# A change to a kernel

A Trainium2 kernel in Tile. Each change is traced through the code before it is run; then its result is given, and at the end why.

## The inputs

From the reference program:

~~~python
D_MODEL = 1024
BATCH = 1
SEQ = 256
DEPTH = 2
DEC_BATCH = 8
DEC_SEQ = 1
PAST_LEN = 256
PAGE_SIZE = 128
HEAD_DIM = 64
MIX_WIDTH = D_MODEL
A_HEADS = (MIX_WIDTH // 2) // HEAD_DIM
A_WIDTH = A_HEADS * HEAD_DIM
B_WIDTH = MIX_WIDTH - A_WIDTH
B_GROUPS = 4
B_GROUP_DIM = B_WIDTH // B_GROUPS
CHUNK = 128
MOBA_BLOCK = 256
MOBA_TOPK = 3
ROPE_THETA = 500000.0
ROPE_DIMS = HEAD_DIM // 4
C_HEADS = (MIX_WIDTH // 2) // HEAD_DIM
C_WIDTH = C_HEADS * HEAD_DIM
D_WIDTH = MIX_WIDTH - C_WIDTH
POOL_WINDOWS = (2, 4, 8, 16)
POOL_GROUPS = len(POOL_WINDOWS)
POOL_GROUP_DIM = D_WIDTH // POOL_GROUPS
POOL_STATE = max(POOL_WINDOWS) - 1
Q_BLOCK = 128
D_FF = ((8 * D_MODEL // 3 + 255) // 256) * 256
CONV_W = 3
EPS = 1e-6
kernel_name = "moba_gmlp_stickbreaking_pool_convffn_step"
~~~

The reference program's inputs, by name, type and shape:

~~~text
x_prompt: float32 [1, 256, 1024]
x_sample: float32 [8, 1, 1024]
cache_l0_kv: float32 [20, 128, 2, 8, 64]
cache_l1_kv: float32 [20, 128, 2, 8, 64]
page_table: int32 [8, 2]
state_l1_pool: float32 [8, 15, 512]
state_ffn_conv: float32 [2, 8, 2, 2816]
l0_norm: float32 [1024]
l0_w_in: float32 [1024, 2560]
l0_sgu_gain: float32 [512]
l0_sgu_w: float32 [4, 128, 128]
l0_sgu_b: float32 [4, 128]
l0_w_out: float32 [1024, 1024]
l1_norm: float32 [1024]
l1_w_in: float32 [1024, 2048]
l1_pool_w: float32 [4, 128, 128]
l1_pool_scale: float32 [512]
l1_w_out: float32 [1024, 1024]
ffn_norm: float32 [2, 1024]
ffn_w_gate: float32 [2, 1024, 2816]
ffn_w_up: float32 [2, 1024, 2816]
ffn_conv_w: float32 [2, 3, 2816]
ffn_conv_b: float32 [2, 2816]
ffn_w_down: float32 [2, 2816, 1024]
final_norm: float32 [1024]
~~~

## The kernel

This version passes the check below.

~~~python
from contextlib import ExitStack
import numpy as np
import concourse.bass as bass
import concourse.tile as tile
from concourse import mybir
from concourse._compat import with_exitstack
F32 = mybir.dt.float32
F32R = mybir.dt.float32r
BF16 = mybir.dt.bfloat16
I32 = mybir.dt.int32
AF = mybir.ActivationFunctionType
ALU = mybir.AluOpType
AX = mybir.AxisListType
PSUM = bass.MemoryType.PSUM
P = 128
D = 1024
KD = D // P
SEQ = 256
NS = 8
T = SEQ + NS
HD = 64
NH = 8
PAST = 256
PAGE = 128
NPG = PAST // PAGE
NPHYS = 20
DFF = 2816
NF = DFF // P
EPS = 1e-6
MMB = 4
KQ = 5
WARM = 18
TH = T // 2
NEG = -1e30
SCALE = HD ** -0.5
POOLW = (2, 4, 8, 16)
NST = 15
def _split_order(ms, ks, group):
    half = len(ks) // 2
    out = []
    head, rest = ms[:group], ms[group:]
    for part in (ks[:half], ks[half:]):
        for m in head:
            out += [(m, k) for k in part]
    for m in rest:
        out += [(m, k) for k in ks]
    return out
def _phases():
    k8 = list(range(KD))
    in0 = [(n, t) for n in ("bv", "q", "k", "bu", "v") for t in range(4)]
    q0 = [(m, k) for k in range(KQ) for m in in0[:4]] + [(m, k) for m in in0[:4] for k in range(KQ, KD)]
    in1 = [(n, t) for n in ("u", "q", "k", "v") for t in range(4)]
    m8 = [("o", t) for t in range(8)]
    kb = [4, 5, 6, 7, 0, 1, 2, 3]
    ff = [(n, j) for j in range(NF) for n in ("g", "u")]
    kf = list(range(NF))
    ph = []
    for l, ins in enumerate((in0, in1)):
        ph.append((f"in{l}", _split_order(ins, k8, 4) if l else q0 + [(m, k) for m in in0[4:] for k in k8]))
        ph.append((f"out{l}", _split_order(m8, kb, 4)))
        ph.append((f"ff{l}", _split_order(ff, k8, 4)))
        ph.append((f"dn{l}", [(m, k) for m in m8 for k in kf]))
    return ph
_PHASES = _phases()
_NB = sum(len(o) for _, o in _PHASES)
C8 = 6
_CHUNKS = [8] * C8 + [16] * ((_NB - 8 * C8) // 16)
assert sum(_CHUNKS) == _NB
_COLS = {"in0": {"q": 0, "k": 4, "v": 8, "bu": 12, "bv": 16}, "in1": {"q": 0, "k": 4, "v": 8, "u": 12}}
def _pack_weights(w_in0, w_out0, w_in1, w_out1, gate, up, down):
    def blocks(w):
        kt, mt = w.shape[0] // P, w.shape[1] // P
        return w.reshape(kt, P, mt, P).transpose(2, 0, 1, 3).reshape(mt * kt, P, P), kt
    mats = {"in0": w_in0, "out0": w_out0, "in1": w_in1, "out1": w_out1}
    for l in range(2):
        mats[f"g{l}"], mats[f"u{l}"], mats[f"dn{l}"] = gate[l], up[l], down[l]
    base, kts, parts, n = {}, {}, [], 0
    for name, w in mats.items():
        b, kts[name] = blocks(w)
        base[name] = n
        parts.append(b)
        n += b.shape[0]
    allb = np.concatenate(parts)
    idx = []
    for ph, order in _PHASES:
        for (n_, t), k in order:
            if ph in _COLS:
                name, m = ph, _COLS[ph][n_] + t
            elif ph.startswith("ff"):
                name, m = n_ + ph[2], t
            else:
                name, m = ph, t
            idx.append(base[name] + m * kts[name] + k)
    out, o = [], 0
    for c in _CHUNKS:
        out.append(allb[np.array(idx[o:o + c])].transpose(1, 0, 2).reshape(-1))
        o += c
    return out
_FIRST = [((0, 2), (0, 1)), ((2, 4), (1, 2)), ((4, 8), (2, 3)), ((8, 12), (3, 4)), ((12, 16), (4, 5)), ((0, 0), (5, 8))]
def _first_cols(i):
    (b, e), (m, n) = _FIRST[i]
    return (KD if i == 0 else 0), (e - b) * P, (n - m) * T
def _pack_first(gain, x, chunks):
    w = np.concatenate([c.reshape(P, -1) for c in chunks[:2]], 1)
    rows = []
    for i, ((b, e), (m, n)) in enumerate(_FIRST):
        rows.append(np.concatenate(([gain] if i == 0 else []) + [w[:, b * P:e * P], x[:, m:n].reshape(P, -1)], 1).reshape(-1))
    return np.concatenate(rows)
_VEC = {}
def _vec_layout():
    o = 0
    for n, w in (("n1", 8), ("f0", 8), ("f1", 8), ("fin", 8), ("sg", 4), ("ps", 4),
                 ("cw", 2 * 3 * NF), ("cb", 2 * NF), ("w00", 4), ("b00", 4)):
        _VEC[n] = (o, w)
        o += w
    return o
_NVEC = _vec_layout()
_CST = {}
def _consts():
    f = np.float32
    parts = []
    def add(name, a):
        full = np.zeros((P, a.shape[1]), f)
        full[: a.shape[0]] = a
        _CST[name] = (sum(x.shape[1] for x in parts), a.shape[1])
        parts.append(full)
    half = 8
    inv = (f(500000.0) ** (-(np.arange(half, dtype=f) * f(2.0) / f(16)))).astype(f)
    pos = np.concatenate([np.arange(SEQ), np.full(NS, PAST)]).astype(f)
    ang = (pos[None, :] * inv[:, None]).astype(f)
    c, s = np.cos(ang.astype(np.float64)).astype(f), np.sin(ang.astype(np.float64)).astype(f)
    C, S = np.ones((P, T), f), np.zeros((P, T), f)
    for b in (0, 64):
        C[b:b + 8], C[b + 8:b + 16] = c, c
        S[b:b + 8], S[b + 8:b + 16] = -s, s
    r = np.arange(P)
    global _ROPE, _EDGE
    _EDGE = np.zeros((P, 384), f)
    _EDGE[r[1:], r[1:]], _EDGE[r, 2 * P + r] = 1, 1
    _ROPE = np.ascontiguousarray(np.concatenate([C, S], 1))
    add("ident", np.eye(P, dtype=f))
    add("m0", np.where(r[None, :] > r[:, None], f(NEG), f(0)).astype(f))
    g32, h32 = r // 32, r % 32
    used = (h32 < 2 * NS)[:, None]
    ts = np.arange(4 * NS)[None, :]
    add("sm", (used & (g32[:, None] == ts // NS) & (h32[:, None] // 2 == ts % NS)).astype(f))
    add("hs", (used & (h32[:, None] % 2 == r[None, :] // HD)).astype(f))
    add("icnt", np.concatenate([np.tile((f(1) / np.minimum(np.arange(16) + 1, w).astype(f))[None, :], (P, 1)) for w in POOLW], 1))
    return np.ascontiguousarray(np.concatenate(parts, 1))
_CST_ARR = _consts()
_INS = [
    ("w", ((_NB - 16) * P * P,)), ("xw", (P * (KD + 16 * P + KD * T),)), ("x", (P, KD * T)), ("vec", (P, _NVEC)), ("cst", _CST_ARR.shape), ("rope", (P, 2 * T)), ("edge", (P, 384)),
    ("kt0", (NPHYS, P, 512)), ("vp0", (NPHYS, P, 512)), ("kt1", (NPHYS, P, 512)), ("vp1", (NPHYS, P, 512)),
    ("cstate", (P, 2 * NF * 2 * NS)), ("pstate", (P, 4 * NS * 16)),
    ("sguw", (P, 512)), ("sgub", (P, 512)), ("poolw", (P, 512)),
]
_OUTS = [
    ("y", (2, P, KD, TH)), ("k0", (P, 4, T)), ("v0", (P, 4, T)), ("bvn", (P, 4, NS)),
    ("k1", (P, 4, T)), ("v1", (P, 4, T)), ("poolp", (P, 4, NST)), ("pools", (P, 4, NS, 16)),
    ("cv0", (P, NF, 10)), ("cv1", (P, NF, 10)), ("cs0", (P, NF, NS)), ("cs1", (P, NF, NS)),
]
@with_exitstack
def tile_decoder_step(ctx: ExitStack, tc: tile.TileContext, a):
    nc = tc.nc
    v, s, g = nc.vector, nc.scalar, nc.gpsimd
    fixed = [False]
    class TensorE:
        @staticmethod
        def keep(i):
            return tc.keep_in_program_order(i) if fixed[0] else i
        def matmul(self, *x, **k):
            return self.keep(nc.tensor.matmul(*x, **k))
        def transpose(self, *x, **k):
            return self.keep(nc.tensor.transpose(*x, **k))
    pe = TensorE()
    con = ctx.enter_context(tc.tile_pool(name="con", bufs=1))
    rawp = ctx.enter_context(tc.tile_pool(name="rawp", bufs=3))
    wsp = ctx.enter_context(tc.tile_pool(name="wsp", bufs=4))
    up = ctx.enter_context(tc.tile_pool(name="up", bufs=24))
    pp = ctx.enter_context(tc.tile_pool(name="pp", bufs=4))
    sm = ctx.enter_context(tc.tile_pool(name="sm", bufs=3))
    psm = ctx.enter_context(tc.tile_pool(name="psm", bufs=MMB, space=PSUM))
    psa = ctx.enter_context(tc.tile_pool(name="psa", bufs=8 - MMB, space=PSUM))
    def f4(name, shape=(P, 4, T), dt=F32):
        return up.tile(list(shape), dt, tag="u", name=name)
    def mv(name):
        return [f4(f"{name}_{x}", dt=F32R) for x in "hl"]
    def hl(tiles, k):
        return tiles[k // 4][0][:, k % 4, :], tiles[k // 4][1][:, k % 4, :]
    def at(name):
        return psa.tile([P, 512], F32, tag="at", name=name)
    X = con.tile([P, KD, T], F32, name="X")
    VEC = con.tile([P, _NVEC], F32, name="VEC")
    CST = con.tile([P, _CST_ARR.shape[1]], F32, name="CST")
    PT = con.tile([1, NS * NPG], I32, name="PT")
    CSTATE = con.tile([P, 2, 2, NF, NS], F32, name="CSTATE")
    C0 = con.tile([P, 2, NF, NS], F32, name="C0")
    PALL = con.tile([P, 4, NS, 16], F32, name="PALL")
    def mmb(name):
        return psm.tile([P, 512], F32, tag="mm", name=name)
    def vec(n):
        o, w = _VEC[n]
        return VEC[:, o:o + w]
    def cst(n):
        o, w = _CST[n]
        return CST[:, o:o + w]
    chunk_of, off = {}, 0
    coff = []
    for ci, c in enumerate(_CHUNKS):
        coff.append(off)
        for t in range(off // 8, (off + c) // 8):
            chunk_of[t] = ci
        off += c
    NT = _NB // 8
    raws, splits = {}, {}
    def late(dst, src):
        tc.keep_in_program_order(nc.sync.dma_start(dst, src))
    def wtiles(tt):
        return [wsp.tile([P, 8 * P], F32R, tag=f"w{x}", name=f"w{x}{tt}") for x in "hl"]
    def raw(ci):
        if ci not in raws:
            n = _CHUNKS[ci] * P
            r = f4(f"raw{ci}", (P, n)) if ci < C8 else rawp.tile([P, n], F32, tag="raw", name=f"raw{ci}")
            o = (coff[ci] - 16) * P * P
            raws[ci] = r
            late(r, a["w"][o:o + P * n].rearrange("(p f) -> p f", p=P))
        return raws[ci]
    LOOK = 3
    pos = [0]
    R0 = []
    def split(t):
        for tt in range(len(splits), min(t + (2 if t == 3 else LOOK), NT - 1) + 1):
            ci = chunk_of[tt]
            for c in range(ci, min(ci + 3, len(_CHUNKS))):
                raw(c)
            o = (tt * 8 - coff[ci]) * P
            src = raws[ci][:, o:o + 8 * P]
            h, l = splits[tt] = wtiles(tt)
            i = s.activation(h, src, AF.Copy)
            if R0 and tt < 8:
                behind(i, last[0])
            i = v.tensor_tensor(l, src, h.bitcast(F32), ALU.subtract)
            if tt == 5:
                behind(i, summed)
        return splits[t]
    spare = (32, 40)
    def run(order, rhs, evac, hooks=None):
        hooks = sorted((hooks or {}).items())
        n = 0
        seen, left, ps = {}, {}, {}
        for m, k in order:
            left[m] = left.get(m, 0) + 1
        for m, k in order:
            i = pos[0]
            pos[0] += 1
            h, l = split(i // 8)
            c = (i % 8) * P
            if m not in ps:
                ps[m] = at(f"mm{i}") if i in spare else psm.tile([P, 512], F32, tag="mm", name=f"mm{i}")
                first = True
            else:
                first = False
            left[m] -= 1
            o = ps[m][:, :T]
            xh, xl = rhs(m, k)
            pe.matmul(o, h[:, c:c + P], xh, start=first, stop=False)
            pe.matmul(o, h[:, c:c + P], xl, start=False, stop=False)
            if i == 0:
                busy(128)
            pe.matmul(o, l[:, c:c + P], xh, start=False, stop=left[m] == 0)
            if left[m] == 0:
                evac(m, o)
            n += 1
            while hooks and n >= round(8 * (hooks[0][0] + 1)):
                for f in hooks.pop(0)[1]:
                    f()
    orders = dict(_PHASES)
    regs = []
    def page_regs(n):
        for i in range(len(regs), len(regs) + n):
            regs.append(nc.sync.value_load(PT[0:1, i:i + 1], min_val=0, max_val=NPHYS - 1))
    CS = f4("ropecs", (P, 2, T))
    first, o = [], 0
    for i in range(len(_FIRST)):
        g_, w_, x_ = _first_cols(i)
        n = g_ + w_ + x_
        r = f4(f"xw{i}", (P, n))
        tc.keep_in_program_order((s if i in (1, 3) else nc.sync).dma_start(r, a["xw"][o:o + P * n].rearrange("(p f) -> p f", p=P)))
        o += P * n
        first.append((r[:, :g_], r[:, g_:g_ + w_], r[:, g_ + w_:].rearrange("p (m t) -> p m t", t=T)))
        if i == 4:
            raw(2)
    tc.keep_in_program_order(s.dma_start(PT, a["pt"]))
    for c in (3, 4):
        raw(c)
        page_regs(2)
    late(CS, a["rope"].rearrange("p (c t) -> p c t", c=2))
    raw(5)
    raw(6)
    page_regs(4)
    late(CST, a["cst"])
    page_regs(8)
    GAIN = first[0][0]
    xin = [x[:, i, :] for _, _, x in first for i in range(x.shape[1])]
    tc.keep_in_program_order(s.preload_act_table_set("natural_log_exp_and_others"))
    warm = con.tile([P, 256], BF16, name="warm")
    tc.keep_in_program_order(v.memset(warm, 1.0))
    pw = at("warm")
    def busy(n):
        tc.keep_in_program_order(pe.matmul(pw[:, :n], warm[:, :P], warm[:, :n], start=True, stop=True))
    for i in range(WARM):
        busy(256)
    ident = cst("ident")
    ones = con.tile([P, P], F32, name="ones")
    v.memset(ones, 1.0)
    onesr = con.tile([P, P], F32R, name="onesr")
    v.tensor_copy(onesr, ones)
    epst = con.tile([P, 1], F32, name="epst")
    v.memset(epst, EPS)
    def operand_tile(dst, m, src, gain, pin=False):
        h, l = dst[0][:, m % 4, :], dst[1][:, m % 4, :]
        i = s.activation(h, src, AF.Copy, scale=gain)
        j = v.scalar_tensor_tensor(l, src, gain, h.bitcast(F32), ALU.mult, ALU.subtract)
        if pin:
            tc.keep_in_program_order(i)
            tc.keep_in_program_order(j)
    class Norm:
        def __init__(self, name):
            self.name, self.acc = name, None
        def add(self, m):
            q = sm.tile([P, T], F32, tag="sq", name=f"sq_{self.name}{m}")
            s.activation(q, X[:, m, :], AF.Square)
            if self.acc is None:
                self.acc = q
            elif m == 1:
                n = sm.tile([P, T], F32, tag="acc", name=f"acc_{self.name}", bufs=2)
                g.tensor_tensor(n, self.acc, q, ALU.add)
                self.acc = n
            else:
                g.tensor_tensor(self.acc, self.acc, q, ALU.add)
        def split(self):
            self.hl = [sm.tile([P, T], F32R, tag=f"n{x}", name=f"n{x}_{self.name}", bufs=1) for x in "hl"]
            halves(*self.hl, self.acc)
        def finish(self):
            return rstd_of(self.hl, 1.0 / D, self.name, w=onesr)
    def rstd_of(parts, scale, name, pin=False, bank=None, w=None):
        p = (bank or at)(f"ns_{name}")
        for i, x in enumerate(parts):
            mm = pe.matmul(p[:, :T], ones if w is None else w, x, start=i == 0, stop=i == len(parts) - 1)
            if pin:
                tc.keep_in_program_order(mm)
        R = sm.tile([P, T], F32, tag="R", name=f"R_{name}", bufs=2)
        s.activation(R, p[:, :T], AF.Ln, bias=epst, scale=scale)
        last[0] = s.activation(R, R, AF.Exp, scale=-0.5)
        return R
    last = [None]
    def behind(i, j):
        tc.add_manual_dep(i.ins, j.ins.name, mybir.DependencyInfo(mybir.DependencyClass.NoSync, mybir.DependencyReason.DATA), reason="order")
    def halves(h, l, src):
        s.activation(h, src, AF.Copy)
        v.tensor_tensor(l, src, h.bitcast(F32), ALU.subtract)
    def page_list(cache, name):
        tiles, todo = [], []
        def load(i):
            if i % NPG == 0:
                tiles.append(f4(f"{name}_{i}", (P, NPG, 512)))
            late(tiles[i // NPG][:, i % NPG, :], cache[bass.ds(regs[i], 1), :, :].rearrange("o p f -> (o p) f"))
        return tiles, [lambda i=i: load(i) for i in range(NS * NPG)]
    def drip_of(todo, n):
        def f():
            for _ in range(min(n, len(todo))):
                todo.pop(0)()
        return f
    def sample_z(name):
        qz = f4(f"qz_{name}", (P, 4, NS, 32))
        g.memset(qz, 0.0)
        return qz
    def sample_q(qz, q4, copy):
        flat = qz.rearrange("p t s c -> p t (s c)")
        for c in range(2):
            b = 64 * c
            copy(flat[b:b + 64, :, c::34], q4[b:b + 64, :, SEQ:T])
        return qz
    def sample_score(ps, qz, kt, seqs):
        for sq in seqs:
            for t in range(4):
                pe.matmul(ps[32 * t:32 * t + 32, :PAST].rearrange("p (g k) -> p g k", g=NPG), qz[:, t, sq, :],
                          kt[sq][:, :, t * P:(t + 1) * P], start=sq == 0, stop=sq == NS - 1, skip_group_check=True)
    def to_pz(src, fn):
        for pg in range(NPG):
            w = src[:, pg * P:(pg + 1) * P].rearrange("p (t x) -> p t x", x=32)[:, :, :2 * NS].rearrange("p t (s c) -> p t s c", c=2)
            for gr in range(2):
                s.activation(PZ[:, pg, 4 * gr:4 * gr + 4, gr * NH:gr * NH + NH].rearrange("p s (t c) -> p t s c", c=2), w[:, :, 4 * gr:4 * gr + 4, :], fn)
    def sample_av(st, pz, vtiles, gr, name):
        if gr == 0:
            st["pv"] = at(f"pv_{name}")
        pv = st["pv"]
        for pg in range(NPG):
            for j in range(4):
                sq = 4 * gr + j
                pe.matmul(pv[32 * j:32 * j + 32, :], pz[:, pg, sq, :], vtiles[sq][:, pg, :],
                          start=gr == 0 and pg == 0, stop=gr == 1 and pg == NPG - 1, skip_group_check=True)
        if gr == 1:
            s.activation(st["msk"], pv, AF.Copy)
    def sample_av_of(st, pz, vtiles, gr, name):
        return lambda: sample_av(st, pz, vtiles, gr, name)
    def sample_out(msk, name):
        po = at(f"po_{name}")
        for t in range(4):
            pe.transpose(po[:, 126 * t:126 * t + P], msk[:, t * P:(t + 1) * P], ident)
        return [(64 * c, 4 * gr, po[64 * c:64 * c + 64, 8 * gr + c::32].rearrange("p (t s) -> p t s", s=4)) for gr in range(2) for c in range(2)]
    PZ = con.tile([P, NPG, NS, 32], F32, name="PZ")
    g.memset(PZ, 0.0)
    qz0 = sample_z("l0")
    def v_pair(vt, src, t, name, bank=None):
        p = (bank or at)(f"vtp_{name}{t}")
        for kb in range(2):
            pe.transpose(p[:, kb * P:(kb + 1) * P], src[:, kb * P:(kb + 1) * P], ident)
        s.activation(vt[:, :, t * P:(t + 1) * P], p[:, :2 * P].rearrange("p (b d) -> p b d", b=2), AF.Copy)
    def av(pav, vt, w, h):
        o = pav[64 * (h % 2):64 * (h % 2) + 64, :SEQ]
        pe.matmul(o, vt[:, 0, h * HD:(h + 1) * HD], w[:, :SEQ], start=True, stop=False)
        pe.matmul(o[:, P:], vt[:, 1, h * HD:(h + 1) * HD], w[:, SEQ:], start=False, stop=True)
    def gelu_set():
        tc.keep_in_program_order(s.preload_act_table_set("gelu_apprx_tanh_and_others"))
    def sigmoid_set():
        tc.keep_in_program_order(s.preload_act_table_set("sigmoid_and_others"))
    def lnexp():
        tc.keep_in_program_order(s.preload_act_table_set("natural_log_exp_and_others"))
    class Hooks(dict):
        def at(self, n, f, *args):
            self.setdefault(n, []).append(lambda: f(*args))
    def conv_prep(l):
        cw = vec("cw")
        w = lambda i: cw[:, (l * 3 + i) * NF:(l * 3 + i + 1) * NF].unsqueeze(2).to_broadcast([P, NF, NS])
        t = sm.tile([P, NF, NS], F32, tag="cprep", name=f"cprep{l}", bufs=1)
        g.tensor_tensor(C0[:, l], CSTATE[:, l, 0], w(0), ALU.mult)
        g.tensor_tensor(t, CSTATE[:, l, 1], w(1), ALU.mult)
        g.tensor_tensor(C0[:, l], C0[:, l], t, ALU.add)
        nc.sync.dma_start(a[f"cs{l}"], CSTATE[:, l, 1])
    def ffn(l, xg, nrm, down_evac, hooks=None):
        cw, cb = vec("cw"), vec("cb")
        wc = lambda i, j: cw[:, (l * 3 + i) * NF + j:(l * 3 + i) * NF + j + 1]
        cvo = sm.tile([P, NF, 10], F32, tag="cvo", name=f"cvo{l}", bufs=1)
        act = [mv(f"a{l}_{i}") for i in range((NF + 3) // 4)]
        half = {}
        R = None
        nrm.split()
        def norm():
            nonlocal R
            R = nrm.finish()
            gelu_set()
        def evac(m, o):
            n, j = m
            if n == "g":
                wk = f4(f"wk{l}_{j}", (P, 2, T))
                C = wk[:, 0, :]
                G = wk[:, 1, :]
                v.tensor_tensor(G, o, R, ALU.mult)
                s.activation(C, G, AF.Identity, scale=wc(2, j), bias=cb[:, l * NF + j:l * NF + j + 1])
                v.scalar_tensor_tensor(C[:, 1:SEQ], G[:, 0:SEQ - 1], wc(1, j), C[:, 1:SEQ], ALU.mult, ALU.add)
                v.scalar_tensor_tensor(C[:, 2:SEQ], G[:, 0:SEQ - 2], wc(0, j), C[:, 2:SEQ], ALU.mult, ALU.add)
                v.tensor_tensor(C[:, SEQ:T], C[:, SEQ:T], C0[:, l, j, :], ALU.add)
                s.activation(cvo[:, j, :], G[:, SEQ - 2:T], AF.Copy)
                s.activation(C, C, AF.Gelu_apprx_tanh)
                half[j] = wk
            else:
                wk = half.pop(j)
                C, A = wk[:, 0, :], wk[:, 1, :]
                v.tensor_tensor(A, o, R, ALU.mult)
                g.tensor_tensor(A, A, C, ALU.mult)
                halves(*hl(act, j), A)
        hk = Hooks()
        hk.at(16 / 8 - 1, norm)
        run(orders[f"ff{l}"], pick(xg), evac, hk)
        nc.sync.dma_start(a[f"cv{l}"], cvo)
        lnexp()
        run(orders[f"dn{l}"], lambda m, k: hl(act, k), down_evac, hooks)
    def residual(gain, name):
        xg = [mv(f"xg_{name}{i}") for i in range(2)]
        nrm = Norm(name)
        def evac(m, o):
            m = m[1]
            v.tensor_tensor(X[:, m, :], X[:, m, :], o, ALU.add)
            operand_tile(xg[m // 4], m, X[:, m, :], gain[:, m:m + 1])
            nrm.add(m)
        return xg, nrm, evac
    def final():
        nrm = Norm("fin")
        gain = vec("fin")
        halves_ = [slice(0, TH), slice(TH, T)]
        sq = sm.tile([P, T], F32, tag="R", name="sq_last", bufs=2)
        keep = tc.keep_in_program_order
        def evac(m, o):
            m = m[1]
            if m < KD - 1:
                v.tensor_tensor(X[:, m, :], X[:, m, :], o, ALU.add)
                nrm.add(m)
                s.activation(X[:, m, :], X[:, m, :], AF.Copy, scale=gain[:, m:m + 1])
                return
            for c in halves_:
                keep(v.tensor_tensor(X[:, m, c], X[:, m, c], o[:, c], ALU.add))
                keep(s.activation(sq[:, c], X[:, m, c], AF.Square))
        def rest():
            p = at("ns_fin")
            R = sm.tile([P, T], F32, tag="R", name="R_fin", bufs=2)
            keep(pe.matmul(p[:, :T], ones, nrm.acc, start=True, stop=False, skip_group_check=True))
            for c in halves_:
                keep(pe.matmul(p[:, c], ones, sq[:, c], start=False, stop=True, skip_group_check=True))
            def rstd(c):
                keep(s.activation(R[:, c], p[:, c], AF.Ln, bias=epst, scale=1.0 / D))
                keep(s.activation(R[:, c], R[:, c], AF.Exp, scale=-0.5))
            for c in halves_:
                rstd(c)
            for i, c in enumerate(halves_):
                Y = f4(f"y{i}", (P, KD, TH))
                cuts = ((0, 4), (4, 8)) if i == 0 else ((0, 4), (4, 6), (6, 8))
                for n, (m, e) in enumerate(cuts):
                    w = min(e, KD - 1)
                    keep(v.tensor_tensor(Y[:, m:w, :], X[:, m:w, c], R[:, c].unsqueeze(1).to_broadcast([P, w - m, TH]), ALU.mult))
                    if e == KD:
                        keep(v.scalar_tensor_tensor(Y[:, w, :], X[:, w, c], gain[:, w:w + 1], R[:, c], ALU.mult, ALU.mult))
                    (s if n % 2 else nc.sync).dma_start(a["y"][i][:, m:e, :], Y[:, m:e, :])
        return evac, rest
    def pick(xg):
        return lambda m, k: hl(xg, k)
    def sub(ph, names):
        return [(m, k) for m, k in orders[ph] if m[0] in names]
    xg = [mv(f"xg_0{i}") for i in range(2)]
    for tt in range(2):
        splits[tt] = wtiles(tt)
    def part(i, eng):
        (b, e), _ = _FIRST[i]
        h, l = [w[:, (b % 8) * P:(b % 8) * P + (e - b) * P] for w in splits[b // 8]]
        src = first[i][1]
        tc.keep_in_program_order(s.activation(h, src, AF.Copy) if eng is s else v.tensor_copy(h, src))
        return lambda: tc.keep_in_program_order(v.tensor_tensor(l, src, h.bitcast(F32), ALU.subtract))
    def whole(tt):
        h, l = splits[tt] = wtiles(tt)
        ci = chunk_of[tt]
        o = (tt * 8 - coff[ci]) * P
        src = raws[ci][:, o:o + 8 * P]
        tc.keep_in_program_order(s.activation(h, src, AF.Copy))
        tc.keep_in_program_order(v.tensor_tensor(l, src, h.bitcast(F32), ALU.subtract))
    low = part(0, v)
    operand_tile(xg[0], 0, xin[0], GAIN[:, 0:1], pin=True)
    low()
    for m in range(1, 5):
        part(m, s)()
        operand_tile(xg[m // 4], m, xin[m], GAIN[:, m:m + 1], pin=True)
    whole(2)
    for m in range(5, KD):
        operand_tile(xg[m // 4], m, xin[m], GAIN[:, m:m + 1], pin=True)
    whole(3)
    keep = tc.keep_in_program_order
    sq0 = [f4(f"sq0_{i}") for i in range(2)]
    def sum0(e, q):
        keep(e.tensor_tensor(q[:, 0:2, :], q[:, 0:2, :], q[:, 2:4, :], ALU.add))
        keep(e.tensor_tensor(q[:, 0, :], q[:, 0, :], q[:, 1, :], ALU.add))
    for m in range(4):
        keep(s.activation(sq0[0][:, m, :], xin[m], AF.Square))
    sum0(g, sq0[0])
    whole(4)
    keep(s.activation(sq0[1][:, 0, :], xin[4], AF.Square))
    keep(s.activation(sq0[1][:, 1:4, :], first[5][2], AF.Square))
    sum0(v, sq0[1])
    summed = keep(v.tensor_tensor(sq0[1][:, 0, :], sq0[0][:, 0, :], sq0[1][:, 0, :], ALU.add))
    rope = f4("rope")
    held = []
    def norm0():
        R = rstd_of([sq0[1][:, 0, :]], 1.0 / D, "n0", True)
        R0.append(R)
        v.tensor_tensor(rope[:, 0, :], CS[:, 0, :], R, ALU.mult)
        v.scalar_tensor_tensor(rope[:, 2, :], CS[:, 1, :], SCALE, R, ALU.mult, ALU.mult)
        v.tensor_tensor(rope[:, 1, :], CS[:, 1, :], R, ALU.mult)
        for m, o in held:
            in0_evac(m, o)
    maskb0 = con.tile([P, 384], BF16, name="maskb0")
    identb = con.tile([P, P], BF16, name="identb")
    def two(x):
        return x.rearrange("p (b k) -> p b k", k=P)[:, 0:3:2, :]
    def masks():
        for b in (0, SEQ):
            tc.keep_in_program_order(s.activation(maskb0[:, b:b + P], cst("m0"), AF.Copy))
        tc.keep_in_program_order(s.activation(identb, ident, AF.Copy))
    q4, k4, v4 = f4("q4"), f4("k4"), f4("v4")
    bv4, bu4 = f4("bv4"), f4("bu4")
    shuf = [(i ^ 8) if i < 16 else i for i in range(32)]
    def in0_evac(m, o):
        n, t = m
        if not R0:
            held.append((m, o))
            return
        if n in "qk":
            d = (q4 if n == "q" else k4)[:, t, :]
            z = sm.tile([P, T], F32, tag="rz", name=f"rz_{n}{t}", bufs=4)
            v.stream_shuffle(z, o, shuf)
            if n == "q":
                v.scalar_tensor_tensor(d, o, SCALE, rope[:, 0, :], ALU.mult, ALU.mult)
            else:
                v.tensor_tensor(d, o, rope[:, 0, :], ALU.mult)
            v.tensor_tensor(z, z, rope[:, 2 if n == "q" else 1, :], ALU.mult)
            v.tensor_tensor(d, d, z, ALU.add)
        else:
            v.tensor_tensor({"v": v4, "bv": bv4, "bu": bu4}[n][:, t, :], o, R0[0], ALU.mult)
    ktiles, kload = page_list(a["kt0"], "K0")
    vtiles, vload = page_list(a["vp0"], "V0")
    st0 = {}
    vt = f4("vt0", (P, 2, 512))
    catA, catB = mv("catA0"), mv("catB0")
    def heads(t):
        return [(q4[b:b + 64, t, :], k4[b:b + 64, t, :]) for b in (0, 64)]
    def s_qk(t):
        pss, hd = [at(f"S0_{2 * t + i}") for i in range(2)], heads(t)
        for ps in pss:
            pe.matmul(two(ps), identb, two(maskb0), start=True, stop=False, skip_group_check=True)
        for ps, (qh, kh) in zip(pss, hd):
            tc.keep_in_program_order(pe.matmul(ps[:, 0:P], qh[:, 0:P], kh[:, 0:P], start=False, stop=False, skip_group_check=True))
        for ps, (qh, kh) in zip(pss, hd):
            tc.keep_in_program_order(pe.matmul(ps[:, P:384], qh[:, P:SEQ], kh[:, 0:SEQ], start=False, stop=True, skip_group_check=True))
        for i, ps in enumerate(pss):
            s_soft(2 * t + i, ps)
    def s_soft(h, ps):
        st = sm.tile([P, 4], F32, tag="st", name=f"st0_{h}")
        v.tensor_reduce(st[:, 0:1], ps[:, 0:P], AX.X, ALU.max, negate=True)
        v.tensor_reduce(st[:, 1:2], ps[:, P:384], AX.X, ALU.max, negate=True)
        pr = pp.tile([P, 384], F32, tag="p", name=f"p0_{h}")
        s.activation(pr[:, 0:P], ps[:, 0:P], AF.Exp, bias=st[:, 0:1], accum_out=st[:, 2:3])
        s.activation(pr[:, P:384], ps[:, P:384], AF.Exp, bias=st[:, 1:2], accum_out=st[:, 3:4])
        v.reciprocal(st[:, 2:4], st[:, 2:4])
        v.tensor_scalar(pr[:, 0:P], pr[:, 0:P], st[:, 2:3], None, ALU.mult)
        s.activation(pr[:, P:384], pr[:, P:384], AF.Copy, scale=st[:, 3:4])
        st0["p", h] = pr
    def s_tr(h):
        pr = st0.pop(("p", h))
        if h % 2 == 0:
            st0["pT", h // 2] = f4(f"pT0_{h // 2}", (P, 2, 384))
        pt = at(f"pt0_{h}")
        for i in range(3):
            pe.transpose(pt[:, i * P:(i + 1) * P], pr[:, i * P:(i + 1) * P], ident)
        s.activation(st0["pT", h // 2][:, h % 2, :], pt[:, :384], AF.Copy)
    def s_av(t):
        w = st0.pop(("pT", t))
        pav = at(f"pav0_{t}")
        for hh in range(2):
            av(pav, vt, w[:, hh, :], 2 * t + hh)
        halves(catA[0][:, t, :SEQ], catA[1][:, t, :SEQ], pav[:, :SEQ])
    L1 = PAST + 1
    def sm_soft():
        own = sm.tile([P, 4, 32], F32, tag="own", name="own", bufs=1)
        g.memset(own, 0.0)
        for c in range(2):
            b = 64 * c
            v.tensor_tensor(own[b:b + 64, :, c:2 * NS:2], q4[b:b + 64, :, SEQ:T], k4[b:b + 64, :, SEQ:T], ALU.mult)
        pS = st0["sc"]
        for t in range(4):
            pe.matmul(pS[32 * t:32 * t + 32, PAST:L1], own[:, t, :], ones[:, 0:1], start=True, stop=True, skip_group_check=True)
        st = sm.tile([P, 2], F32, tag="sts", name="sts", bufs=1)
        v.tensor_reduce(st[:, 0:1], pS[:, :L1], AX.X, ALU.max, negate=True)
        pr = pp.tile([P, L1], F32, tag="p", name="psamp")
        s.activation(pr, pS[:, :L1], AF.Exp, bias=st[:, 0:1], accum_out=st[:, 1:2])
        v.reciprocal(st[:, 1:2], st[:, 1:2])
        v.tensor_scalar(pr, pr, st[:, 1:2], None, ALU.mult)
        ow = sm.tile([P, 4 * NS], F32, tag="ow", name="ow", bufs=1)
        v.tensor_scalar(ow, cst("sm"), pr[:, PAST:L1], None, ALU.mult)
        st0["ps"], st0["ow"] = pr, ow
    def sm_tr():
        pr = st0["ps"]
        pP = mmb("pP")
        for pg in range(NPG):
            pe.transpose(pP[:, pg * P:(pg + 1) * P], pr[:, pg * P:(pg + 1) * P], ident)
        to_pz(pP, AF.Copy)
        pO = mmb("pO")
        pe.matmul(pO[:, :4 * NS], cst("hs"), st0["ow"], start=True, stop=True)
        ob = sm.tile([P, 4, NS], F32, tag="ob", name="ob", bufs=1)
        s.activation(ob, pO[:, :4 * NS].rearrange("p (t s) -> p t s", s=NS), AF.Copy)
        st0["ob"] = ob
        st0["msk"] = f4("msk0", (P, 512))
    def sm_out():
        osam = sm.tile([P, 4, NS], F32, tag="osam", name="osam", bufs=1)
        v.tensor_tensor(osam, st0["ob"], v4[:, :, SEQ:T], ALU.mult)
        for b, q, po in sample_out(st0["msk"], "l0"):
            o = osam[b:b + 64, :, q:q + 4]
            v.tensor_tensor(o, o, po, ALU.add)
        halves(catA[0][:, :, SEQ:T], catA[1][:, :, SEQ:T], osam)
    sguc = f4("sguc", (P, 2, 4, P))
    def sgu_load():
        late(sguc[:, 0], a["sguw"].rearrange("p (g t) -> p g t", t=P))
        late(sguc[:, 1], a["sgub"].rearrange("p (g t) -> p g t", t=P))
        tril = sm.tile([P, P], F32, tag="tril", name="tril", bufs=1)
        tc.keep_in_program_order(v.tensor_scalar(tril, cst("m0"), 0.0, None, ALU.is_lt))
        v.tensor_tensor(tril, tril, ident, ALU.add)
        g.tensor_tensor(sguc[:, 0], sguc[:, 0], tril.unsqueeze(1).to_broadcast([P, 4, P]), ALU.mult)
    def sum4(e, t4, name):
        acc = sm.tile([P, T], F32, tag="acc", name=name, bufs=2)
        tc.keep_in_program_order(e.tensor_tensor(acc, t4[:, 0, :], t4[:, 1, :], ALU.add))
        e.tensor_tensor(acc, acc, t4[:, 2, :], ALU.add)
        e.tensor_tensor(acc, acc, t4[:, 3, :], ALU.add)
        return acc
    SUM1, SUM2 = v, v
    def gm_first():
        gelu_set()
        tc.keep_in_program_order(s.activation(bv4, bv4, AF.Gelu_apprx_tanh))
        lnexp()
    def gm_mean():
        st0["acc"] = sum4(SUM1, bv4, "bsum")
    def gm_var():
        pmu = mmb("pmu")
        pe.matmul(pmu[:, :T], ones, st0["acc"], start=True, stop=True)
        mu = sm.tile([P, T], F32, tag="sq", name="mu")
        s.activation(mu, pmu[:, :T], AF.Copy, scale=1.0 / 512)
        v.tensor_tensor(bv4, bv4, mu.unsqueeze(1).to_broadcast([P, 4, T]), ALU.subtract)
        sq4 = f4("sq4")
        s.activation(sq4, bv4, AF.Square)
        st0["acc"] = sum4(SUM2, sq4, "bsq")
    def gm_norm():
        Rb = rstd_of([st0["acc"]], 1.0 / 512, "sgu", bank=mmb)
        for t in range(4):
            v.scalar_tensor_tensor(bv4[:, t, :], bv4[:, t, :], vec("sg")[:, t:t + 1], Rb, ALU.mult, ALU.mult)
        bvn = sm.tile([P, 4, NS], F32, tag="bvn", name="bvn", bufs=1)
        g.tensor_copy(bvn, bv4[:, :, SEQ:T])
        nc.sync.dma_start(a["bvn"], bvn)
        st0["vgt"] = f4("vgt", (P, 2, 512))
    def gm_tr(t):
        v_pair(st0["vgt"], bv4[:, t, :], t, "sgu", mmb)
    def gm_own():
        wide = lambda n: vec(n).unsqueeze(2).to_broadcast([P, 4, NS])
        bs = bv4[:, :, SEQ:T]
        g.tensor_tensor(bs, bs, wide("w00"), ALU.mult)
        g.tensor_tensor(bs, bs, wide("b00"), ALU.add)
    def gm_gate(t):
        pf = mmb(f"pf{t}")
        for c in range(2):
            pe.matmul(pf[:, c * P:(c + 1) * P], st0["vgt"][:, c, t * P:(t + 1) * P], sguc[:, 0, t, :], start=True, stop=True)
        v.tensor_tensor(bv4[:, t, :SEQ].rearrange("p (c t) -> p c t", c=2), pf[:, :SEQ].rearrange("p (c t) -> p c t", c=2),
                        sguc[:, 1, t, :].unsqueeze(1).to_broadcast([P, 2, P]), ALU.add)
        v.tensor_tensor(bu4[:, t, :], bu4[:, t, :], bv4[:, t, :], ALU.mult)
        halves(catB[0][:, t, :], catB[1][:, t, :], bu4[:, t, :])
    def gm_gelu():
        i = s.preload_act_table_set("gelu_apprx_tanh_and_others")
        tc.keep_in_program_order(i)
        behind(i, last[0])
        tc.keep_in_program_order(s.activation(bu4, bu4, AF.Gelu_apprx_tanh))
        lnexp()
    hk = Hooks()
    fixed[0] = True
    blk = lambda b, f, *x: hk.at(b / 8 - 1, f, *x)
    def sm_q():
        st0["qz"] = sample_q(qz0, q4, lambda o, i: s.activation(o, i, AF.Copy))
    def sm_score():
        st0["sc"] = at("sc0")
        sample_score(st0["sc"], st0["qz"], ktiles, range(NS))
    def late_x(m):
        late(X[:, m:m + 2, :], a["x"].rearrange("p (m t) -> p m t", t=T)[:, m:m + 2, :])
    for n in range(8):
        blk(24 + 8 * n, drip_of(kload, 2))
        blk(80 + 8 * n, drip_of(vload, 2))
    for m in range(0, KD, 2):
        blk(120 + 4 * m, late_x, m)
    blk(34, norm0)
    blk(40, masks)
    blk(44, gm_first)
    blk(64, late, VEC, a["vec"])
    blk(72, sm_q)
    for t, b in enumerate((86, 97, 108, 121)):
        blk(b, s_qk, t)
    for t, b in enumerate((103, 116, 129, 142)):
        blk(b, s_tr, 2 * t)
        blk(b, s_tr, 2 * t + 1)
    blk(96, sgu_load)
    blk(100, gm_mean)
    blk(113, gm_var)
    blk(131, sm_score)
    blk(131, sm_soft)
    blk(131, gm_gelu)
    blk(130, gm_norm)
    blk(140, sm_tr)
    blk(144, lambda: nc.sync.dma_start(a["k0"], k4))
    for t in range(4):
        blk((149, 149, 151, 151)[t], gm_tr, t)
    blk(155, gm_own)
    for t in range(4):
        blk((155, 155, 158, 158)[t], gm_gate, t)
    for t, b in enumerate((146, 154, 162)):
        if b <= 160:
            blk(b, lambda t=t: v_pair(vt, v4[:, t, :], t, "v0"))
    for i, b in enumerate((157, 159)):
        blk(b, sample_av_of(st0, PZ, vtiles, i, "l0"))
    run(orders["in0"], pick(xg), in0_evac, hk)
    nc.sync.dma_start(a["v0"], v4)
    hk = Hooks()
    for t, b in enumerate((146, 154, 162) + (163,)):
        if b > 160:
            blk(b - 160, lambda t=t: v_pair(vt, v4[:, t, :], t, "v0"))
    blk(4, sm_out)
    for t in range(4):
        blk(8, s_av, t)
    late(CSTATE, a["cstate"].rearrange("p (l i j s) -> p l i j s", l=2, i=2, j=NF))
    for l in range(2):
        conv_prep(l)
    xg, nrm, evac = residual(vec("f0"), "f0")
    run(orders["out0"], pick([catA, catB]), evac, hk)
    norm_f = nrm
    xg1, nrm1, evac = residual(vec("n1"), "n1")
    ktiles, kload = page_list(a["kt1"], "K1")
    vtiles, vload = page_list(a["vp1"], "V1")
    hk = Hooks()
    for n in range(8):
        hk.at(n, drip_of(kload, 2))
    ffn(0, xg, norm_f, evac, hk)
    late(PALL, a["pstate"].rearrange("p (g s i) -> p g s i", g=4, s=NS))
    xg = xg1
    nrm1.split()
    q4, k4, v4 = f4("q4b"), f4("k4b"), f4("v4b")
    vt = f4("vt1", (P, 2, 512))
    catA, catB = mv("catA1"), mv("catB1")
    pw = f4("pw", (P, 4, P))
    late(pw, a["poolw"].rearrange("p (g d) -> p g d", d=P))
    plp = sm.tile([P, 4, NST], F32, tag="plp", name="plp", bufs=1)
    icnt = cst("icnt").rearrange("p (g i) -> p g i", g=4)
    st1 = {}
    qz1 = sample_z("l1")
    R = None
    def norm1():
        nonlocal R
        R = nrm1.finish()
        sigmoid_set()
    edge = f4("edge", (P, 384))
    late(edge, a["edge"])
    keeps = [con.tile([P, 385], F32, name=f"keep{i}") for i in range(2)]
    for z in keeps:
        g.memset(z[:, P:P + 1], 0.0)
        g.memset(z[:, 384:385], 0.0)
    def stick(w, z, t):
        n, keep = 384, keeps[t % 2]
        for a0, a1 in ((1, P), (P + 1, n)):
            s.activation(keep[:, a0:a1], z[:, a0:a1], AF.Sigmoid, scale=-1.0)
        s.activation(w, z, AF.Sigmoid)
        v.tensor_tensor_scan(keep[:, 1:n][:, ::-1], keep[:, 1:n][:, ::-1], edge[:, 1:][:, ::-1], 0.0, ALU.mult, ALU.max)
        v.tensor_tensor(w, w, keep[:, 1:], ALU.mult)
    def stick_all(w, z):
        n = PAST
        keep = pp.tile([P, n], F32, tag="p", name="keep_s")
        s.activation(keep, z, AF.Sigmoid, scale=-1.0)
        s.activation(w, z, AF.Sigmoid)
        v.tensor_tensor_scan(keep[:, ::-1], keep[:, ::-1], edge[:, P:P + 1].to_broadcast([P, n]), 1.0, ALU.mult, ALU.max)
        v.tensor_tensor(w[:, :n - 1], w[:, :n - 1], keep[:, 1:], ALU.mult)
    def z_qk(t):
        pss = [at(f"Z1_{2 * t + i}") for i in range(2)]
        hd = [(q4[b:b + 64, t, :], k4[b:b + 64, t, :]) for b in (0, 64)]
        for ps, (qh, kh) in zip(pss, hd):
            pe.matmul(ps[:, 0:P], qh[:, 0:P], kh[:, 0:P], start=True, stop=False, skip_group_check=True)
        for ps, (qh, kh) in zip(pss, hd):
            pe.matmul(ps[:, P:384], qh[:, P:SEQ], kh[:, 0:SEQ], start=False, stop=True, skip_group_check=True)
        for i, ps in enumerate(pss):
            w = st1["w", 2 * t + i] = pp.tile([P, 384], F32, tag="p", name=f"w1_{2 * t + i}")
            stick(w, ps[:, :384], 2 * t + i)
        if t == 3:
            lnexp()
    def z_tr(t):
        pT = st1["pT", t] = f4(f"pT1_{t}", (P, 2, 384))
        for hh in range(2):
            w, pt = st1.pop(("w", 2 * t + hh)), at(f"pt1_{2 * t + hh}")
            for i in range(3):
                pe.transpose(pt[:, i * P:(i + 1) * P], w[:, i * P:(i + 1) * P], ident)
            s.activation(pT[:, hh, :], pt[:, :384], AF.Copy)
    def z_av(t):
        pav, pT = at(f"pav1_{t}"), st1.pop(("pT", t))
        for hh in range(2):
            av(pav, vt, pT[:, hh, :], 2 * t + hh)
        halves(catA[0][:, t, :SEQ], catA[1][:, t, :SEQ], pav[:, :SEQ])
    def zs_score():
        ps = at("sc1")
        sample_score(ps, sample_q(qz1, q4, v.tensor_copy), ktiles, range(NS))
        w = st1["zs"] = pp.tile([P, PAST], F32, tag="p", name="zs")
        stick_all(w, ps[:, :PAST])
    def zs_tr():
        pP = mmb("pP1")
        for pg in range(NPG):
            pe.transpose(pP[:, pg * P:(pg + 1) * P], st1["zs"][:, pg * P:(pg + 1) * P], ident)
        to_pz(pP, AF.Copy)
        st1["msk"] = f4("msk1", (P, 512))
    def zs_out():
        osam = sm.tile([P, 4, NS], F32, tag="osam", name="osam1", bufs=1)
        for b, q, po in sample_out(st1["msk"], "l1"):
            v.tensor_copy(osam[b:b + 64, :, q:q + 4], po)
        halves(catA[0][:, :, SEQ:T], catA[1][:, :, SEQ:T], osam)
    PW = 16
    U, A, B = [f4(f"pool{x}", (P, 4, PW + SEQ)) for x in "uab"]
    for z in (U, A, B):
        g.memset(z[:, :, 0:PW], 0.0)
    pl = f4("pl")
    def pool_in(t, o):
        v.tensor_tensor(U[:, t, PW:], o[:, :SEQ], R[:, :SEQ], ALU.mult)
        v.tensor_tensor(PALL[:, t, :, NST], o[:, SEQ:T], R[:, SEQ:T], ALU.mult)
    def pool_sum():
        g.tensor_copy(plp, U[:, :, PW + SEQ - NST:])
        src = U
        for t, W in enumerate(POOLW):
            d = A if t % 2 == 0 else B
            v.tensor_tensor(d[:, t:, PW:], src[:, t:, PW:], src[:, t:, PW - W // 2:PW + SEQ - W // 2], ALU.add)
            src = d
            v.scalar_tensor_tensor(pl[:, t, :SEQ], src[:, t, PW:], 1.0 / W, U[:, t, PW:], ALU.mult, ALU.subtract)
            hd = sm.tile([P, 16], F32, tag="hd", name=f"hd{t}", bufs=2)
            v.tensor_tensor(hd[:, :W], src[:, t, PW:PW + W], icnt[:, t, :W], ALU.mult)
            v.tensor_tensor(pl[:, t, :W], hd[:, :W], U[:, t, PW:PW + W], ALU.subtract)
            ss = sm.tile([P, NS], F32, tag="ss", name=f"ss{t}", bufs=2)
            v.tensor_reduce(ss, PALL[:, t, :, 16 - W:16], AX.X, ALU.add)
            v.scalar_tensor_tensor(pl[:, t, SEQ:T], ss, 1.0 / W, PALL[:, t, :, NST], ALU.mult, ALU.subtract)
    def pool_mix(t):
        pm = mmb(f"pm{t}")
        pe.matmul(pm[:, :T], pw[:, t, :], pl[:, t, :], start=True, stop=True)
        hh, ll = catB[0][:, t, :], catB[1][:, t, :]
        gs = vec("ps")[:, t:t + 1]
        s.activation(hh, pm[:, :T], AF.Copy, scale=gs)
        v.scalar_tensor_tensor(ll, pm[:, :T], gs, hh.bitcast(F32), ALU.mult, ALU.subtract)
    def in1_evac(m, o):
        n, t = m
        if n == "q":
            v.scalar_tensor_tensor(q4[:, t, :], o, SCALE, R, ALU.mult, ALU.mult)
        elif n == "u":
            pool_in(t, o)
        else:
            v.tensor_tensor((k4 if n == "k" else v4)[:, t, :], o, R, ALU.mult)
    hk = Hooks()
    fixed[0] = True
    blk = lambda b, f, *x: hk.at(b / 8 - 1, f, *x)
    blk(14, norm1)
    blk(33, pool_sum)
    for n in range(8):
        blk(40 + 8 * n, drip_of(vload, 2))
    blk(72, zs_score)
    blk(82, zs_tr)
    for t, b in enumerate((80, 93, 105, 117)):
        blk(b, z_qk, t)
    for t, b in enumerate((91, 104, 116)):
        blk(b, z_tr, t)
    blk(84, late, a["poolp"], plp)
    blk(84, late, a["pools"], PALL)
    blk(112, late, a["k1"], k4)
    for i, b in enumerate((62, 66, 70, 76)):
        blk(b, pool_mix, i)
    for t, b in enumerate((110, 118, 126)):
        blk(b, lambda t=t: v_pair(vt, v4[:, t, :], t, "v1", mmb))
    for i, b in enumerate((109, 112)):
        blk(b, sample_av_of(st1, PZ, vtiles, i, "l1"))
    run(orders["in1"], pick(xg), in1_evac, hk)
    hk = Hooks()
    blk(1, zs_out)
    blk(2, z_tr, 3)
    blk(6, lambda: v_pair(vt, v4[:, 3, :], 3, "v1"))
    for t in range(4):
        blk(9, z_av, t)
    blk(12, late, a["v1"], v4)
    xg, nrm, evac = residual(vec("f1"), "f1")
    run(orders["out1"], pick([catA, catB]), evac, hk)
    norm_f = nrm
    evac, rest = final()
    ffn(1, xg, norm_f, evac)
    rest()
def _lay(inp):
    f = {n: np.asarray(x) for n, x in inp.items()}
    x = np.concatenate([f["x_prompt"].reshape(SEQ, D), f["x_sample"].reshape(NS, D)])
    col = lambda w: w.reshape(-1, P).T
    kt = lambda c: c[:, :, 0].reshape(NPHYS, P, 4, P).transpose(0, 3, 2, 1).reshape(NPHYS, P, 512)
    vecs = {"n1": col(f["l1_norm"]), "f0": col(f["ffn_norm"][0]), "f1": col(f["ffn_norm"][1]),
            "fin": col(f["final_norm"]), "sg": col(f["l0_sgu_gain"]), "ps": col(f["l1_pool_scale"]),
            "cw": col(f["ffn_conv_w"].reshape(-1)), "cb": col(f["ffn_conv_b"].reshape(-1)),
            "w00": np.tile(f["l0_sgu_w"][:, 0, 0][None, :], (P, 1)), "b00": np.tile(f["l0_sgu_b"][:, 0][None, :], (P, 1))}
    ws = _pack_weights(f["l0_w_in"], f["l0_w_out"], f["l1_w_in"], f["l1_w_out"], f["ffn_w_gate"], f["ffn_w_up"], f["ffn_w_down"])
    xt = x.T.reshape(KD, P, T).transpose(1, 0, 2)
    return {
        "w": np.concatenate(ws[2:]),
        "xw": _pack_first(col(f["l0_norm"]), xt, ws),
        "x": xt.reshape(P, KD * T),
        "vec": np.concatenate([vecs[n] for n in _VEC], 1),
        "cst": _CST_ARR,
        "rope": _ROPE,
        "edge": _EDGE,
        "kt0": kt(f["cache_l0_kv"]), "vp0": f["cache_l0_kv"][:, :, 1].reshape(NPHYS, P, 512),
        "kt1": kt(f["cache_l1_kv"]), "vp1": f["cache_l1_kv"][:, :, 1].reshape(NPHYS, P, 512),
        "pt": f["page_table"].reshape(1, NS * NPG),
        "cstate": f["state_ffn_conv"].reshape(2, NS, 2, NF, P).transpose(4, 0, 2, 3, 1).reshape(P, -1),
        "pstate": np.pad(f["state_l1_pool"].reshape(NS, NST, 4, P).transpose(3, 2, 0, 1), ((0, 0), (0, 0), (0, 0), (0, 1))).reshape(P, -1),
        "sguw": f["l0_sgu_w"].transpose(2, 0, 1).reshape(P, 512),
        "sgub": np.tile(f["l0_sgu_b"].reshape(1, 512), (P, 1)),
        "poolw": f["l1_pool_w"].transpose(1, 0, 2).reshape(P, 512),
    }
def kernel(**inputs):
    import concourse.bacc as _bacc
    from concourse.bass_utils import run_bass_kernel_spmd as _run
    nc = _bacc.Bacc("TRN2", target_bir_lowering=False, num_devices=1)
    lay = _lay(inputs)
    arrays, aps = {}, {}
    for n, arr in lay.items():
        arr = np.ascontiguousarray(arr)
        arrays["in_" + n] = arr
        aps[n] = nc.dram_tensor("in_" + n, arr.shape, mybir.dt.from_np(arr.dtype), kind="ExternalInput").ap()
    for n, shape in _OUTS:
        aps[n] = nc.dram_tensor("out_" + n, shape, F32, kind="ExternalOutput").ap()
    with tile.TileContext(nc, schedule_with_timeline_sim=True) as tc:
        tile_decoder_step(tc, aps)
    r = _run(nc, [arrays], core_ids=[0])
    o = {n: np.asarray(r.results[0]["out_" + n]) for n, _ in _OUTS}
    y = o["y"].transpose(0, 3, 2, 1).reshape(T, D)
    def kv(k, w):
        st = np.stack([o[k].transpose(2, 1, 0).reshape(T, NH, HD), o[w].transpose(2, 1, 0).reshape(T, NH, HD)], 1)
        return st[None, :SEQ], st[SEQ:, None]
    kv0p, kv0s = kv("k0", "v0")
    kv1p, kv1s = kv("k1", "v1")
    bvn = o["bvn"].transpose(2, 1, 0).reshape(NS, 1, 512)
    poolp = o["poolp"].transpose(2, 1, 0).reshape(1, NST, 512)
    pools = o["pools"][..., 1:].transpose(2, 3, 1, 0).reshape(NS, NST, 512)
    cvp, cvs = [], []
    for l in range(2):
        cv = o[f"cv{l}"].transpose(2, 1, 0).reshape(10, DFF)
        cs = o[f"cs{l}"].transpose(2, 1, 0).reshape(NS, DFF)
        cvp.append(cv[None, 0:2])
        cvs.append(np.stack([cs, cv[2:10]], 1))
    out = (y[None, :SEQ], y[SEQ:, None], kv0p, kv0s, bvn, kv1p, kv1s, poolp, pools, np.stack(cvp), np.stack(cvs))
    return tuple(np.ascontiguousarray(z) for z in out)
~~~

## The check

Each version is built for the chip and then run in the instruction-level simulator with its race detector on. The run must end, and the outputs must be finite and agree with the reference within bounds. A version can fail by a data race, a semaphore race, a deadlock, NaN or inf, wrong values, a read of memory that it has not written, or a refusal by the build. The simulator fills memory that was never written with NaN and refuses most reads of bytes that still belong to an earlier tile. Tile gives a tile its slot at its first write; tiles of one tag take their slots in the order in which the code first writes them, while other ready work may be reordered; a deadlock over slots is found when the kernel is built.

## Change 1, to the kernel above

~~~diff
--- before.py
+++ after.py
@@ -177,7 +177,7 @@
     rawp = ctx.enter_context(tc.tile_pool(name="rawp", bufs=3))
     wsp = ctx.enter_context(tc.tile_pool(name="wsp", bufs=4))
     up = ctx.enter_context(tc.tile_pool(name="up", bufs=24))
-    pp = ctx.enter_context(tc.tile_pool(name="pp", bufs=4))
+    pp = ctx.enter_context(tc.tile_pool(name="pp", bufs=5))
     sm = ctx.enter_context(tc.tile_pool(name="sm", bufs=3))
     psm = ctx.enter_context(tc.tile_pool(name="psm", bufs=MMB, space=PSUM))
     psa = ctx.enter_context(tc.tile_pool(name="psa", bufs=8 - MMB, space=PSUM))
@@ -748,7 +748,7 @@
     def sm_q():
         st0["qz"] = sample_q(qz0, q4, lambda o, i: s.activation(o, i, AF.Copy))
     def sm_score():
-        st0["sc"] = at("sc0")
+        st0["sc"] = mmb("sc0")
         sample_score(st0["sc"], st0["qz"], ktiles, range(NS))
     def late_x(m):
         late(X[:, m:m + 2, :], a["x"].rearrange("p (m t) -> p m t", t=T)[:, m:m + 2, :])
@@ -762,17 +762,17 @@
     blk(44, gm_first)
     blk(64, late, VEC, a["vec"])
     blk(72, sm_q)
-    for t, b in enumerate((86, 97, 108, 121)):
-        blk(b, s_qk, t)
-    for t, b in enumerate((103, 116, 129, 142)):
+    for t in range(4):
+        blk((97, 121)[t // 2], s_qk, t)
+    for t, b in enumerate((109, 114, 131, 142)):
         blk(b, s_tr, 2 * t)
         blk(b, s_tr, 2 * t + 1)
     blk(96, sgu_load)
     blk(100, gm_mean)
     blk(113, gm_var)
-    blk(131, sm_score)
-    blk(131, sm_soft)
-    blk(131, gm_gelu)
+    blk(121, sm_score)
+    blk(121, sm_soft)
+    blk(121, gm_gelu)
     blk(130, gm_norm)
     blk(140, sm_tr)
     blk(144, lambda: nc.sync.dma_start(a["k0"], k4))
@@ -784,17 +784,17 @@
     for t, b in enumerate((146, 154, 162)):
         if b <= 160:
             blk(b, lambda t=t: v_pair(vt, v4[:, t, :], t, "v0"))
-    for i, b in enumerate((157, 159)):
-        blk(b, sample_av_of(st0, PZ, vtiles, i, "l0"))
     run(orders["in0"], pick(xg), in0_evac, hk)
     nc.sync.dma_start(a["v0"], v4)
     hk = Hooks()
     for t, b in enumerate((146, 154, 162) + (163,)):
         if b > 160:
             blk(b - 160, lambda t=t: v_pair(vt, v4[:, t, :], t, "v0"))
-    blk(4, sm_out)
+    for i in range(2):
+        blk(5, sample_av_of(st0, PZ, vtiles, i, "l0"))
     for t in range(4):
-        blk(8, s_av, t)
+        blk(5, s_av, t)
+    blk(9, sm_out)
     late(CSTATE, a["cstate"].rearrange("p (l i j s) -> p l i j s", l=2, i=2, j=NF))
     for l in range(2):
         conv_prep(l)
@@ -840,7 +840,7 @@
         v.tensor_tensor(w, w, keep[:, 1:], ALU.mult)
     def stick_all(w, z):
         n = PAST
-        keep = pp.tile([P, n], F32, tag="p", name="keep_s")
+        keep = sm.tile([P, T], F32, tag="sq", name="keep_s")[:, :n]
         s.activation(keep, z, AF.Sigmoid, scale=-1.0)
         s.activation(w, z, AF.Sigmoid)
         v.tensor_tensor_scan(keep[:, ::-1], keep[:, ::-1], edge[:, P:P + 1].to_broadcast([P, n]), 1.0, ALU.mult, ALU.max)
@@ -870,7 +870,7 @@
             av(pav, vt, pT[:, hh, :], 2 * t + hh)
         halves(catA[0][:, t, :SEQ], catA[1][:, t, :SEQ], pav[:, :SEQ])
     def zs_score():
-        ps = at("sc1")
+        ps = mmb("sc1")
         sample_score(ps, sample_q(qz1, q4, v.tensor_copy), ktiles, range(NS))
         w = st1["zs"] = pp.tile([P, PAST], F32, tag="p", name="zs")
         stick_all(w, ps[:, :PAST])
@@ -929,11 +929,11 @@
     blk(33, pool_sum)
     for n in range(8):
         blk(40 + 8 * n, drip_of(vload, 2))
-    blk(72, zs_score)
-    blk(82, zs_tr)
-    for t, b in enumerate((80, 93, 105, 117)):
-        blk(b, z_qk, t)
-    for t, b in enumerate((91, 104, 116)):
+    blk(86, zs_score)
+    for t in range(4):
+        blk((86, 104)[t // 2], z_qk, t)
+    blk(94, zs_tr)
+    for t, b in enumerate((94, 98, 116, 124)):
         blk(b, z_tr, t)
     blk(84, late, a["poolp"], plp)
     blk(84, late, a["pools"], PALL)
@@ -942,15 +942,14 @@
         blk(b, pool_mix, i)
     for t, b in enumerate((110, 118, 126)):
         blk(b, lambda t=t: v_pair(vt, v4[:, t, :], t, "v1", mmb))
-    for i, b in enumerate((109, 112)):
-        blk(b, sample_av_of(st1, PZ, vtiles, i, "l1"))
     run(orders["in1"], pick(xg), in1_evac, hk)
     hk = Hooks()
-    blk(1, zs_out)
-    blk(2, z_tr, 3)
-    blk(6, lambda: v_pair(vt, v4[:, 3, :], 3, "v1"))
+    blk(3, lambda: v_pair(vt, v4[:, 3, :], 3, "v1"))
+    for i in range(2):
+        blk(5, sample_av_of(st1, PZ, vtiles, i, "l1"))
     for t in range(4):
-        blk(9, z_av, t)
+        blk(5, z_av, t)
+    blk(9, zs_out)
     blk(12, late, a["v1"], v4)
     xg, nrm, evac = residual(vec("f1"), "f1")
     run(orders["out1"], pick([catA, catB]), evac, hk)
~~~

### Trace

1. The diff, hunk by hunk.
- `pp` goes from 4 to 5 slots of tag `p` (1536 B each).
- `sc0` moves from tag `at` to tag `mm`.
- Layer 0 `s_qk` moves to blocks 97, 97, 121, 121. `s_tr` moves to 109, 114, 131, 142. `sm_score`, `sm_soft` and `gm_gelu` move from 131 to 121.
- Layer 0 `sample_av` moves from 157/159 to out0 block 5, `s_av` from 8 to 5, `sm_out` from 4 to 9.
- `keep_s` moves from `pp` to tag `sq` of `sm`, sliced to 256 columns.
- `sc1` moves to tag `mm`.
- Layer 1: `zs_score` at 86, `z_qk` at 86, 86, 104, 104, `zs_tr` at 94, `z_tr` at 94, 98, 116, 124.
- Layer 1 `sample_av` and `z_av` move to out1 block 5, `zs_out` to 9, and the last `v_pair` to 3.

2. Does the fifth `pp` slot fit? The Trainium skill's SBUF page gives about 208 KiB usable, about 212800 B.
- Tag `u`: the largest tile is a pool tile, 4*272*4 = 4352 B, times 24 = 104448.
- `rawp` 3*8192 = 24576. `wsp` 8*4096 = 32768. `pp` 5*1536 = 7680.
- `con`: 8448+896+1920+64+2816+1408+2048+512+512+512+32+2048+768+256+3136 = 25376.
- `sm`: sq 3168, acc 2112, nh/nl 2112, R 2112, rz 4224, st 96, own 512, sts 32, ow/ob/osam 384, tril 512, bvn 128, cprep 704, cvo 896, plp 256, hd 128, ss 64 = 17440.
- The total is 212288, which is about 500 B under. By this sum the space holds, narrowly.

3. Where do the layer 0 projections end? `in0` lists `("bv", "q", "k", "bu", "v")`, four tiles each, eight blocks per tile. The counter `n` rises by one per block, and a hook fires at `n >= round(8 * (hooks[0][0] + 1))`, which is `n >= b`, after that block's evac.
- bv: n = 1..32 (its four tiles interleaved).
- q tiles end at 40, 48, 56, 64.
- k tiles end at 72, 80, 88, 96.
- bu tiles end at 104, 112, 120, 128.
- v tiles end at 136, 144, 152, 160.

4. Does `s_qk` at 97 have its operands? Pairs t = 0 and 1 need q4 and k4 rows 0 and 1, complete at 80. Pairs 2 and 3 run at 121, after 96. Both are written. At 97 four `at` banks are taken and each is read by its own softmax. The `s_tr` transposes at 109 come later in the fixed order and wait on those reads for their banks. The 121 pairs likewise take banks whose earlier readers precede them.

5. Do the `p` slots cycle? p0_0..p0_3 use four at 97 and are read by `s_tr` at 109 and 114. At 121, p0_4..p0_7 and psamp need five, and the earlier readers were all issued before that point. No cycle appears here.

6. Is `sc0` sound in tag `mm`? At 121 the open accumulation is bu tile 3 in one `mm` bank. `sc0` takes another. `sample_score` needs ktiles, whose drips run at 24..80, and qz from 72. `sm_soft` reads the bank out and nothing reads it afterwards. That closes.

7. What does `gm_gelu` read at 121? Its line is `tc.keep_in_program_order(s.activation(bu4, bu4, AF.Gelu_apprx_tanh))`, over all of `[P, 4, T]`. The writer is `v.tensor_tensor({"v": v4, "bv": bv4, "bu": bu4}[n][:, t, :], o, R0[0], ALU.mult)` in `in0_evac`.
- t = 0 is written at n = 104, t = 1 at 112, t = 2 at 120.
- t = 3 accumulates over n = 121..128, and `left[m]` reaches 0 only at 128.
- At n = 121 just the first of its eight blocks has been issued.

So `bu4[:, 3, :]` has no writer before the gelu.

8. Could another line fill those 264 columns? `bu4` comes from `f4("bu4")` with no memset. The `held` path covers only tiles evacuated before `norm0` at 34, which are the bv tiles. `gm_gate` touches bu4 at 155 and later. Dependencies follow the order in which code is traced, so the evac for t = 3, traced afterwards, is ordered behind the gelu and cannot supply it. Nothing closes the question: the read meets unwritten bytes on every schedule.

9. What lies in those bytes? Tag `u` has 24 slots. First writes before bu4's at n = 104 include raw2..raw5 (4), ropecs (1), xw (6), qz (1), xg (4), sq0 (2), rope (1), bv4, q4 and k4 (3), and the eight K0 tiles: 30 already. bu4 therefore lands in a slot used earlier, and its t = 3 part still holds another tile's bytes. The simulator refuses that read; had the slot been fresh, it would hold NaN fill.

10. Does moving `gm_gelu` ahead of `gm_norm` at 130 matter? `last[0]` now names the Exp of `n0`, already traced, so `behind` points backwards and forms no cycle.

11. Out0 hunk. PZ was filled by `to_pz` at 140, and `vt` is complete after `v_pair` at 2 and 3, ahead of `s_av` at 5. `kb` begins with 4..7, and the head group covers 4*4 = 16 blocks before catA is read. `sm_out` at 9 writes catA columns 256..263 before n = 17.

12. Layer 1 hunk. In in1 the order is u, q, k, v: q ends at 64, k tiles 0 and 1 at 72 and 80, k at 96. `z_qk` 0 and 1 at 86 and 2 and 3 at 104 follow their inputs. `zs_score` at 86 needs q4 and K1. Zs plus w1_0..w1_3 fit the five slots, and `keep_s` has its own `sq` slot of 264 columns. `zs_out` at 9 also precedes catA's first use.

13. Weighing. Space is tight but sums under the limit, and the slot and bank moves close. The one certain fault is step 7: the gelu over `bu4` issued at block 121, while its last quarter is first written at 128. It precedes any value comparison, and being a read of another tile's leftover bytes it should be refused as such. Were the run to go on, that quarter would also miss its gelu. The forecast is a failed check by an unwritten read.

Verdict before the run: it reads memory that it has not written, or goes out of bounds (chance of passing: 3 in 100).

### Result

The version read memory that it had not written, or went out of bounds.

~~~text
RuntimeError: Attempt to read data for sbuf tensor bu4_354 (id: 54) accessed memory that's potentially conflicting with
  - raw5_143 (line 185, id: 23)
~~~

## Trying a fix

Step 7 found this fault, and step 9 foresaw its form: the refused read of `bu4_354` (id 54) meets bytes of `raw5_143` (id 23). The gelu must follow the evac at 128; block 131 also restores its place behind `gm_norm` at 130.

~~~diff
--- before.py
+++ after.py
@@ -773,5 +773,5 @@
     blk(121, sm_score)
     blk(121, sm_soft)
-    blk(121, gm_gelu)
+    blk(131, gm_gelu)
     blk(130, gm_norm)
     blk(140, sm_tr)
~~~

At 131 all four `bu4` tiles are written, the last at 128, and `gm_gate` reads them only from 155. `sm_score` and `sm_soft` stay at 121 on operands complete by 96. The risk is a fault later than the first read, mainly in layer 1: at 72 tag `u` asks for 25 of 24 slots while K1 is held, yet `pool_mix` at 76 frees two. The failing version already got past the build, so a pass is likely. Chance of passing: 88 in 100.

The patched version passed the check.

The patched version passed, so block 131 comes late enough for the gelu; it was not run on a chip. The patch cures the fault. It gives up one part of the change, the gelu's move ahead of block 131. Block 128 is the earliest hook that the evac of tile 3 allows, and was not tried. The run tested the other hunks together, none of them alone.

## Why change 1 failed

The rule, from the stated check and the message: most reads of bytes that still belong to an earlier tile are refused, this gelu's read of `bu4` among them. A tile takes its slot at its first write, and dependencies follow the traced order, so a later evac cannot feed an earlier gelu. Before the change, the hook at 131 put the gelu over `bu4` behind the evac of its last row at 128.

A chip would be harmed by the code's own order (not run): row 3 would be overwritten by the later evac without its gelu, giving wrong `catB` values.

The trace in hindsight. Step 7 decided the case, and it holds. Step 8 holds too: no other line writes row 3 first. Step 9 holds in its count of 30 earlier tiles against 24 slots and in its form of the failure. The build got through to a simulated run, which settles the doubt in step 2 over the fifth `pp` slot. The bank moves, the block 5 and 9 hooks and the layer 1 schedule also stand in the patched version.

To carry over. When a hook on a whole multi-row tile moves to an earlier block, compute the block at which each row's evac fires, and check that the last row's evac is traced before the hook. In `run` the evac of a block comes before the hooks of that block, so an equal block is late enough where the evac itself writes the row, not where it only puts the tile in `held` until `norm0`.
